# A change to a kernel

A Trainium2 kernel in Tile. Each change is traced through the code before it is run; then its result is given, and at the end why.

## The inputs

From the reference program:

~~~python
D_MODEL = 1024
BATCH = 1
SEQ = 1024
DEPTH = 1
N_MEM = 256
D_MIX = D_MODEL
RET_WIDTH = D_MIX // 2
RET_HEADS = 4
RET_HEAD_DIM = RET_WIDTH // RET_HEADS
POOL_WIDTH = D_MIX - RET_WIDTH
POOL_WINDOWS = (2, 4, 8, 16)
POOL_GROUP = POOL_WIDTH // len(POOL_WINDOWS)
IN_COLS = 4 * RET_WIDTH + POOL_WIDTH
CHUNK = 128
ROPE_BASE = 10000.0
XA_HEADS = 4
XA_HEAD_DIM = D_MODEL // XA_HEADS
D_FF = ((8 * D_MODEL // 3 + 255) // 256) * 256
CONV_WIDTH = 3
EPS = 1e-6
DEPTH_2 = 2
N_A_LAYERS = DEPTH_2 // 2
N_B_LAYERS = DEPTH_2 - N_A_LAYERS
HEAD_DIM = 128
GDN_HEADS = D_MODEL // HEAD_DIM
GDN_DK = HEAD_DIM
GDN_DV = HEAD_DIM
GDN_WIDTH = GDN_HEADS * HEAD_DIM
CONV_K = 4
CHUNK_2 = 64
FOX_HEADS = D_MODEL // HEAD_DIM
FOX_WIDTH = FOX_HEADS * HEAD_DIM
Q_BLOCK = 128
_drawn_inputs = setup_inputs
def setup_inputs(seed=0):
    out = dict(first_inputs(seed))
    for name, value in second_inputs(seed + 1).items():
        if name != "x":
            out[name + "_2"] = value
    return out
def setup_inputs(seed=0):
    import zlib
    import numpy as np
    out = dict(_drawn_inputs(seed))
    spreads = {}
    factors = {'ret_gn_g': 5.262,
     'xa_norm_g': 8.0,
     'mem_norm_g': 8.0,
     'ffn_norm_g': 3.037,
     'ffn_conv_b': 6.038,
     'kv_k_norm_2': 3.038,
     'fox_q_norm_2': 4.098}
    for name, (base, spread) in spreads.items():
        noise = np.random.default_rng([zlib.crc32(name.encode()), seed]).standard_normal(out[name].shape)
        drawn = base * np.exp(spread * noise) if base else spread * noise
        out[name] = __import__('jax').numpy.asarray(drawn.astype(out[name].dtype))
    for name, factor in factors.items():
        out[name] = (out[name] * factor).astype(out[name].dtype)
    return out
~~~

## The kernel

This version passes the check below. Parts that the changes do not touch are left out, as marked.

~~~python
import heapq
from contextlib import ExitStack, nullcontext
import numpy as np
import concourse.bass as bass
import concourse.tile as tile
from concourse import mybir
from concourse._compat import with_exitstack
F32 = mybir.dt.float32
F32R = mybir.dt.float32r
I32 = mybir.dt.int32
AF = mybir.ActivationFunctionType
ALU = mybir.AluOpType
# ... lines 13 to 16 left out
S = 1024
D = 1024
NKT = 8
# ... lines 20 to 26 left out
def _consts():
# ... lines 28 to 35 left out
    for h in range(4):
        lg = np.log1p(-(2.0 ** (-5.0 - h)))
        diff = p[None, :] - p[:, None]
        r[:, R_DMAT + h * 128:R_DMAT + (h + 1) * 128] = np.where(diff >= 0, np.exp(lg * np.maximum(diff, 0)), 0.0) * kscale
# ... lines 40 to 49 left out
for _n, _k in (("mix_norm_g", 8), ("ret_gn_g", 4), ("pool_scale", 4), ("xa_norm_g", 8), ("mem_norm_g", 8),
               ("ffn_norm_g", 8), ("final_norm_g", 8), ("gdn_pre_norm_2", 8), ("gdn_o_norm_2", 1),
               ("gdn_post_norm_2", 8), ("kv_norm_2", 8), ("kv_k_norm_2", 1), ("fox_pre_norm_2", 8),
               ("fox_q_norm_2", 1), ("ffn_conv_b", 44)):
    P1[_n] = (_o, _k)
    _o += _k
P1_COLS = _o
POOL_ORDER = (3, 2, 1, 0)
VZ = [("v", 0), ("z", 0), ("v", 1), ("v", 2), ("v", 3), ("z", 1), ("z", 2), ("z", 3)]
# ... lines 59 to 65 stand in the diff
        b.append((name, 0, 8, c0, 128, gain))
    for ft in range(8):
        full("xa_wkv", ft * 128)
    for cg in range(4):
        for half in range(2):
            b.append(("xa_wkv", half * 512, 4, 1024 + cg * 256, 256, None))
    for h in range(4):
        for part in (2, 3, 0, 1):
            full("w_in", part * 512 + h * 128)
# ... lines 75 to 77 left out
        for ft in range(8):
            full(name, ft * 128)
    for ft in range(4, 8):
# ... lines 81 to 84 left out
    for i, n in DOWN:
        for ft in range(8):
            b.append(("ffn_w_down", i * 128, n, ft * 128, 128, None))
# ... lines 88 to 92 left out
    for r0 in (0, 512):
        for cb in range(4):
            b.append(("gdn_w_out_2", r0, 4, cb * 256, 256, None))
    for ft in range(8):
# ... lines 97 to 103 left out
    for cg in range(4):
        for half in range(2):
            b.append(("fox_w_out_2", half * 512, 4, cg * 256, 256, None))
# ... lines 107 to 132 left out
T = dict(xw=6, nr0=2, nrm=2, gq0=10, gat0=1, gat1=3, gk1=1, gk2=7, gq=6, gq2=1, gk0=1, b0s=12, b1s=13, b0=12, b1=10,
# ... lines 134 to 138 left out
def tile_block(ctx, tc, t, out, dbg=None, stop=99):
    nc = tc.nc
    dbg = dbg or {}
    def dump(name, src, sub=None):
        if name in dbg:
            dst = dbg[name] if sub is None else sub(dbg[name])
            nc.sync.dma_start(out=dst, in_=src)
    mm = nc.tensor.matmul
    const = ctx.enter_context(tc.tile_pool(name="const", bufs=1))
    wp = ctx.enter_context(tc.tile_pool(name="wp", bufs=1))
    ab = ctx.enter_context(tc.tile_pool(name="ab", bufs=1))
    tiny = ctx.enter_context(tc.tile_pool(name="tiny", bufs=1))
    dram = ctx.enter_context(tc.tile_pool(name="dram", bufs=1, space=DRAM))
    ps_ctx = ctx.enter_context(ExitStack())
    psg = ps_ctx.enter_context(tc.tile_pool(name="psg", bufs=4, space=PSUM))
    psm = ps_ctx.enter_context(tc.tile_pool(name="psm", bufs=4, space=PSUM))
    def pg(shape=(128, 512)):
        return psg.tile(list(shape), F32, tag="g", name="g")
# ... lines 157 to 160 left out
    strict = cst[:, C_STRICT:C_TRI]
    tri = cst[:, C_TRI:C_NEG]
    par = const.tile([128, 3, 128], F32, name="par")
    warm = const.tile([128, 1], F32, name="warm")
    nc.vector.memset(warm, 0.0)
    nc.scalar.activation(out=warm, in_=warm, func=AF.Square)
    nc.sync.dma_start(out=par, in_=t["params"])
    def prm(name, k=0, n=1):
        o = P1[name][0] + k
# ... lines 170 to 177 stand in the diff
    wq = _blocks()
    wnext = [0, 0]
    wready, wdma = {}, {}
    held_back = {"ffn_w_up"}
    LOOK = 2
    def wload(i):
        _, _, nk, _, ncols, gain = wq[i]
        pool, bufs = (p0, 4) if i < 16 else (wp, 2)
        raw = pool.tile([128, nk, ncols], F32, tag="wraw", name="wraw", bufs=bufs)
        with tc.issue_after(wdma[i - 1].ins) if 0 < i < 20 else nullcontext():
            wdma[i] = nc.sync.dma_start(out=raw, in_=t["w_blocks"][i][:, :nk * ncols].rearrange("p (k c) -> p k c", k=nk))
        hi, lo = [wp.tile([128, nk, ncols], F32R, tag=nm, name=nm, bufs=3) for nm in ("whi", "wlo")]
        wsplit(hi, lo, raw, nk, gain)
        wready[i] = hi, lo
# ... lines 192 to 199 stand in the diff
        pair = wp.tile([128, 8, 2, n], F32R, tag="wpair", name="wpair")
        wsplit(pair[:, :, 0], pair[:, :, 1], raw, 8, gain)
        return pair
    def wtake(held=0):
        i = wnext[0]
        wnext[0] += 1
        wahead(i + LOOK + 1 - held)
        return wready.pop(i)
    def wahead(n):
        while wnext[1] < min(n, len(wq)) and wq[wnext[1]][0] not in held_back:
            wload(wnext[1])
            wnext[1] += 1
    def gemm_ft(consume, nk=NKT, act=None, order=None):
        whi, wlo = wtake()
        hi, lo = act or (ahi, alo)
        ps = [pg(), pg()]
        order = order or range(nk)
        for kt in order:
            for hf in range(2):
                c = slice(hf * 512, (hf + 1) * 512)
                mm(ps[hf], whi[:, kt, :], hi[kt][:, c], start=(kt == order[0]), stop=False)
                mm(ps[hf], whi[:, kt, :], lo[kt][:, c], start=False, stop=False)
            for hf in range(2):
                c = slice(hf * 512, (hf + 1) * 512)
# ... lines 224 to 231 stand in the diff
            if kt == 5 and mid is not None:
                mid()
            mm(ps, whi[:, kt], ahi[kt][:, c], start=(kt == 0), stop=False)
# ... lines 235 to 243 stand in the diff
                                                 op0=ALU.mult, op1=ALU.subtract)
    def rsqrt(y, ss, scale, eps):
        p, n = y.shape
        x = tiny.tile([p, n], F32, tag="rs_x", name="rs_x", bufs=4)
        a = tiny.tile([p, n], F32, tag="rs_a", name="rs_a", bufs=4)
        v = nc.vector
        v.tensor_scalar(x, ss, scale, eps, op0=ALU.mult, op1=ALU.add)
        v.tensor_scalar(y.bitcast(I32), x.bitcast(I32), -0.5, float(0x5F3759DF), op0=ALU.mult, op1=ALU.add)
        for _ in range(3):
# ... lines 253 to 260 left out
    up_d = dram.tile([AHEAD, 128, 2, 512], F32, name="up_d")
# ... lines 262 to 276 left out
        ps = pm((n, 128))
# ... lines 278 to 281 left out
    def token_sums(acc, n=8):
        ss = tiny.tile([128, 8], F32, tag="tsum", name="tsum", bufs=3)
        for a in range(0, n, 4):
            w = min(4, n - a)
            ps = pm((128, w, 128))
            for j in range(w):
                nc.tensor.transpose(ps[:, j], acc[:, (a + j) * 128:(a + j + 1) * 128], ident)
            nc.vector.tensor_reduce(out=ss[:, a:a + w], in_=ps, axis=AX.X, op=ALU.add)
        return ss[:, :n]
    def rope_tables(pool):
# ... lines 292 to 315 left out
        nc.scalar.activation(out=sinx, in_=ang, func=AF.Sin, scale=rc[:, R_SIGN:R_SIGN + 1])
        nc.scalar.activation(out=cos, in_=red, func=AF.Sin, scale=-1.0, bias=halfpi)
    rtc = ctx.enter_context(ExitStack())
# ... lines 319 to 324 left out
    with tc.tile_pool(name="p0", bufs=1, reuse_waits="tile") as p0:
# ... lines 326 to 332 left out
        def squares(acc, src, first, n):
            if first:
                nc.scalar.activation(out=acc, in_=src, func=AF.Square)
                return
            sq = p0.tile([128, n], F32, tag=f"sq{n}", name="sq", bufs=2)
            nc.scalar.activation(out=sq, in_=src, func=AF.Square)
            nc.gpsimd.tensor_tensor(acc, acc, sq, op=ALU.add)
        def load_mem(k):
            nc.sync.dma_start(out=memt[:, k:k + 2], in_=t["mem_t"][k * 128:(k + 2) * 128].rearrange("(k p) m -> p k m", p=128))
            for kt in (k, k + 1):
                last = split(mhi[:, kt], mlo[:, kt], memt[:, kt], scale=prm("mem_norm_g", kt))
            return last
        def load_x(kt):
            x = p0.tile([128, S], F32, tag="x", name="x", bufs=3)
            nc.sync.dma_start(out=x, in_=t["x_t"][kt * 128:(kt + 1) * 128])
            split(ahi[kt], alo[kt], x, scale=prm("mix_norm_g", kt))
            squares(xacc, x, kt == 0, S)
        def norm_of(acc, r, rb, n, row):
            rsqrt(r, token_sums(acc, n), 1.0 / D, EPS)
            to_rows(r, row, p0)
            nc.sync.dma_start(out=rb, in_=row.to_broadcast([128, n * 128]))
        kst = p0.tile([128, 8, 256], F32, name="kst")
        vst = p0.tile([128, 2, 1024], F32, name="vst")
        def wk_ft(ft):
            whi, wlo = wtake()
            ps = pg((128, 256))
# ... lines 359 to 363 left out
        def wv_cg(cg):
            ps = [pg((128, 256)), pg((128, 256))]
            for half in range(2):
                whi, wlo = wtake()
# ... lines 368 to 374 left out
            for b in range(2):
                nc.scalar.activation(out=vst[:, b, cg * 256:(cg + 1) * 256], in_=ps[b], func=AF.Copy, scale=rm[:, b:b + 1])
# ... lines 377 to 380 left out
        for ft in range(8):
# ... lines 382 to 392 left out
        for kt in range(8):
# ... lines 394 to 398 left out
        dump("kst", kst)
        dump("vst", vst)
        dump("h0", ahi[3].bitcast(F32))
    with tc.tile_pool(name="p1", bufs=1, reuse_waits="tile") as p1:
# ... lines 403 to 405 left out
        def rope(dst):
            def consume(hf, ps):
# ... lines 408 to 414 left out
            return consume
        def normed(dst, off):
            def consume(hf, ps):
                v.tensor_tensor(dst[:, off + hf * 512:off + (hf + 1) * 512], ps, rxb[:, hf * 512:(hf + 1) * 512], op=ALU.mult)
            return consume
        def ret_gemm(h):
            vT = p1.tile([128, S], F32, tag="vT", name="vT")
            gs = p1.tile([128, PAD + S], F32, tag="gs", name="gs", bufs=2)[:, PAD:]
            gemm_ft(lambda hf, ps: nc.scalar.copy(vT[:, hf * 512:(hf + 1) * 512], ps))
# ... lines 424 to 436 left out
        def retention(h, tiles):
# ... lines 438 to 445 left out
            for src, dst, sc in ((kT, kN, rc[:, R_ZETA + h:R_ZETA + h + 1]), (vT, vN, None)):
                for a in range(2):
                    ps = pm((128, 4, 128))
                    for j in range(4):
                        n = a * 4 + j
                        nc.tensor.transpose(ps[:, j], src[:, n * 128:(n + 1) * 128], ident)
                    if sc is None:
                        v.tensor_tensor(dst[:, a * 4:a * 4 + 4], ps,
                                        rx[:, a * 4:a * 4 + 4].unsqueeze(2).to_broadcast([128, 4, 128]), op=ALU.mult)
                    else:
                        nc.scalar.activation(out=dst[:, a * 4:a * 4 + 4], in_=ps, func=AF.Copy, scale=sc)
            st = p1.tile([128, 8, 128], F32, tag="vT", name="st")
            sT = p1.tile([128, 8, 128], F32, tag="sT", name="sT")
            for a in range(2):
# ... lines 460 to 469 left out
                for j in range(4):
                    n = a * 4 + j
                    if n == 0:
                        v.tensor_copy(st[:, 1], pk[:, 0])
# ... lines 474 to 478 left out
            for a in range(2):
# ... lines 480 to 487 left out
                sq = p1.tile([128, 512], F32, tag="m1", name="sq", bufs=2)
# ... lines 489 to 493 left out
            for a in range(2):
# ... lines 495 to 500 left out
                v.scalar_tensor_tensor(out=yraw[h][:, c], in0=ps.rearrange("p a b -> p (a b)"),
                                       scalar=prm("ret_gn_g", h), in1=gs[:, c], op0=ALU.mult, op1=ALU.mult)
        def pool_gemm(g):
# ... lines 504 to 508 left out
            while step < w:
# ... lines 510 to 516 left out
            v.scalar_tensor_tensor(out=pl[:, 16:], in0=cur[:, PAD + 16:], scalar=1.0 / w, in1=u[:, PAD + 16:],
                                   op0=ALU.mult, op1=ALU.subtract)
            v.tensor_tensor(pl[:, :16], cur[:, PAD:PAD + 16], cnt, op=ALU.mult)
            v.tensor_tensor(pl[:, :16], pl[:, :16], u[:, PAD:PAD + 16], op=ALU.subtract)
            split(plhi, pllo, pl)
            return plhi, pllo
        def pool_out(g, pl):
            for hf in range(2):
# ... lines 525 to 529 left out
                nc.scalar.activation(out=yraw[4 + g][:, c], in_=ps, func=AF.Copy, scale=prm("pool_scale", g))
# ... lines 531 to 534 left out
        raw = p1.tile([128, 4, 128], F32, tag="m1", name="pwraw", bufs=2)
        nc.sync.dma_start(out=raw, in_=t["pool_w"][0].rearrange("g c d -> c g d"))
        split(pwhi, pwlo, raw)
        for g in POOL_ORDER:
            pool_out(g, pool_gemm(g))
        for kt in (0, 1, 2, 3, 7, 6, 5, 4):
            for hf in range(2):
                c = slice(hf * 512, (hf + 1) * 512)
                split(ahi[kt][:, c], alo[kt][:, c], yraw[kt][:, c])
            dump("ycat", yraw[kt], lambda d: d[kt])
    rtc.close()
    res_ctx = ctx.enter_context(ExitStack())
    res = res_ctx.enter_context(tc.tile_pool(name="res", bufs=1, reuse_waits="tile"))
    def new_acc(tag="acc", pool=None):
        return (pool or res).tile([128, S], F32, tag=tag, name=tag)
    def add_square(acc, first, src, c, sq=None):
        if sq is None:
            sq = acc[:, c] if first else res.tile([128, 512], F32, tag="sq", name="sq", bufs=2)
        nc.scalar.activation(out=sq, in_=src, func=AF.Square)
        if not first:
            nc.gpsimd.tensor_tensor(acc[:, c], acc[:, c], sq, op=ALU.add)
    def row_bcast(dst, col):
        for a in range(2):
# ... lines 558 to 561 left out
            nc.scalar.copy(dst[:, a * 512:(a + 1) * 512], ps.rearrange("p a b -> p (a b)"))
    def norm_stat(acc, hf):
        ss = tiny.tile([128, 4], F32, tag="hss", name="hss", bufs=2)
        r = tiny.tile([128, 4], F32, tag="hr", name="hr", bufs=2)
        ps = pm((128, 4, 128))
        for j in range(4):
            nc.tensor.transpose(ps[:, j], acc[:, hf * 512 + j * 128:hf * 512 + (j + 1) * 128], ident)
        nc.vector.tensor_reduce(out=ss, in_=ps, axis=AX.X, op=ALU.add)
        rsqrt(r, ss, 1.0 / D, EPS)
        yield
        ps = pm((128, 4, 128))
        for j in range(4):
            mm(ps[:, j], r[:, j:j + 1].to_broadcast([128, 128]), ident, start=True, stop=True)
        yield ps.rearrange("p a b -> p (a b)")
    def residual_add(ft, hf, ps, acc, sq=None):
        c = slice(hf * 512, (hf + 1) * 512)
        nc.vector.tensor_tensor(xT[ft][:, c], ps, xT[ft][:, c], op=ALU.add)
        if acc is not None:
            add_square(acc, ft == 0, xT[ft][:, c], c, sq)
    def split_x(gain):
        for kt in range(8):
            for hf in range(2):
                c = slice(hf * 512, (hf + 1) * 512)
                last = split(ahi[kt][:, c], alo[kt][:, c], xT[kt][:, c], scale=gain[:, kt:kt + 1])
        return last
    acc = new_acc()
    xT = [res.tile([128, S], F32, tag=f"xT{i}", name=f"xT{i}") for i in range(8)]
    for ft in range(8):
        nc.sync.dma_start(out=xT[ft], in_=t["x_t"][ft * 128:(ft + 1) * 128])
        gemm_ft(lambda hf, ps: residual_add(ft, hf, ps, acc), order=(0, 1, 2, 3, 7, 6, 5, 4))
        dump("x1", xT[ft], lambda d: d[ft])
    if stop <= 1:
        return
    with tc.tile_pool(name="p3", bufs=1, reuse_waits="tile") as p3:
        for ft in range(4):
            nc.sync.dma_start(out=x1_d[ft], in_=xT[ft])
        split_x(prm("xa_norm_g", 0, 8))
        ss = token_sums(acc)
# ... lines 600 to 603 left out
        def xa_query(ft):
            q[ft] = [p3.tile([128, S], F32R, tag=nm, name=nm, bufs=3) for nm in ("qhi", "qlo")]
            def consume(hf, ps):
                c = slice(hf * 512, (hf + 1) * 512)
                split(q[ft][0][:, c], q[ft][1][:, c], ps)
            gemm_ft(consume)
        def xa_load(h):
            kv[h] = []
            raw = p3.tile([128, 2, 2, 256], F32, tag="phi", name="kvraw", bufs=2)
            for i, (nm, src) in enumerate((("k", kt_d[:, 2 * h:2 * h + 2]), ("v", v_d[:, :, h * 256:(h + 1) * 256]))):
                hi, lo = [p3.tile([128, 2, 256], F32R, tag=nm + o, name=nm + o, bufs=2) for o in ("hi", "lo")]
                nc.sync.dma_start(out=raw[:, i], in_=src)
                split(hi, lo, raw[:, i])
                kv[h] += [hi, lo]
        def xa_scores(h, hf):
            p = p3.tile([128, 4, 256], F32, tag="p", name="p", bufs=2)
            mx = tiny.tile([128, 4], F32, tag="mx", name="mx", bufs=2)
            sm = tiny.tile([128, 4], F32, tag="sm", name="sm", bufs=2)
            n0 = hf * 4
            khi, klo = kv[h][:2]
            for a in range(2):
# ... lines 625 to 634 left out
                nc.vector.tensor_reduce(out=mx[:, c2], in_=ps, axis=AX.X, op=ALU.max)
                nc.vector.scalar_tensor_tensor(out=mx[:, c2], in0=mx[:, c2], scalar=-1.0,
                                               in1=r16[:, n0 + a * 2:n0 + a * 2 + 2], op0=ALU.mult, op1=ALU.mult)
                for j in range(2):
                    i = a * 2 + j
                    nc.scalar.activation(out=p[:, i], in_=ps[:, j], func=AF.Exp, scale=r16[:, n0 + i:n0 + i + 1],
# ... lines 641 to 645 left out
        def xa_values(h, hf, p):
            phi, plo = [p3.tile([128, 2, 512], F32R, tag=nm, name=nm, bufs=2) for nm in ("phi", "plo")]
            for mb in range(2):
# ... lines 649 to 651 left out
                split(phi[:, mb], plo[:, mb], ps.rearrange("p a b -> p (a b)"))
            c = slice(hf * 512, (hf + 1) * 512)
            vhi, vlo = kv[h][2:]
            for fb in range(2):
                kt = 2 * h + fb
                ps = pg()
# ... lines 658 to 662 left out
                if kt < 4:
                    nc.scalar.copy(xT[kt][:, c], ps)
                else:
                    split(ahi[kt][:, c], alo[kt][:, c], ps)
# ... lines 667 to 669 left out
        ps = {}
        for h in range(4):
# ... lines 672 to 680 left out
            elif h == 2:
# ... lines 682 to 685 left out
                for kt in range(4):
                    for hf in range(2):
                        c = slice(hf * 512, (hf + 1) * 512)
                        split(ahi[kt][:, c], alo[kt][:, c], xT[kt][:, c])
                    nc.sync.dma_start(out=xT[kt], in_=x1_d[kt])
# ... lines 691 to 694 left out
        acc = new_acc()
        def xo_put(ft, hf, ps):
            residual_add(ft, hf, ps, acc)
            c = slice(hf * 512, (hf + 1) * 512)
            nc.sync.dma_start(out=x2_d[ft, :, c], in_=xT[ft][:, c])
        mano = ctx.enter_context(ExitStack())
        mano.enter_context(tc.manual_schedule(engines={mybir.EngineType.PE}))
        for ft in range(4):
            gemm_ft(lambda hf, ps: xo_put(ft, hf, ps))
        for ft in range(4, 7):
            half_ft(wtake(), 0, lambda hf, ps: xo_put(ft, hf, ps))
    gfp = const.tile([128, 8], F32, name="gfp")
    gf2 = const.tile([128, 8], F32, name="gf2")
    nc.vector.tensor_tensor(gf2, prm("final_norm_g", 0, 8), prm("final_norm_g", 0, 8), op=ALU.mult)
    nc.vector.tensor_tensor(gfp, prm("final_norm_g", 0, 8), prm("gdn_pre_norm_2", 0, 8), op=ALU.mult)
    v = nc.vector
    stc = ExitStack()
    stp = stc.enter_context(tc.tile_pool(name="stp", bufs=1, side="right", reuse_waits="tile"))
    op = {}
    for nm in ("B11", "B21", "T2"):
        op[nm] = [stp.tile([128, 4, 512], F32R, name=nm + x) for x in "hl"]
    for i, nm in enumerate(("T1", "T3", "B22", "T4")):
        op[nm] = [x[:, 2 * i:2 * i + 2].rearrange("p a (b c) -> p (a b) c", b=2) for x in (ahi_t, alo_t)]
    raws, units, ups = {}, {}, {}
    first_up = next(i for i, x in enumerate(wq) if x[0] == "ffn_w_up")
    h0, h1 = slice(0, 512), slice(512, 1024)
    def two():
        return stp.tile([128, 2, 512], F32, tag="two", name="two")
    def up_raw(n, pool, tag):
# ... lines 724 to 731 stand in the diff
        g.tensor_tensor(rv[:, 0], rg[:, 0], rv[:, 0], op=ALU.subtract)
        g.tensor_tensor(sm[:, 0], rv[:, 1], rv[:, 0], op=ALU.subtract)
        raws[j] = rg, rv, sm
    UNITS = [(0, j) for j in range(AHEAD)] + [(1, 0), (1, 1), (2, 0), (3, 0), (3, 1)]
    for j in range(2, AHEAD):
        UNITS += [(1, j)] + ([(3, j - 1)] if j > 2 else []) + [(2, j)]
    for j in range(AHEAD, NFF):
        UNITS += [(0, j), (1, j), (3, j - 1), (2, j)]
    UNITS.append((3, NFF - 1))
    made = [0]
    def up_make(n=1):
        for u, j in UNITS[made[0]:made[0] + n]:
            made[0] += 1
            hi, lo = units[u, j] = [wp.tile([128, 2, 4, 128], F32R, tag=nm, name=nm, bufs=3) for nm in ("whi", "wlo")]
            if u == 0 and j < AHEAD:
# ... lines 747 to 753 stand in the diff
            elif u == 2:
                split(hi[:, 0], lo[:, 0], rv[:, 0])
                if j == 0:
                    split(hi[:, 1], lo[:, 1], raws[1][1][:, 0])
            else:
                split(hi[:, 0], lo[:, 0], rg[:, 0])
                split(hi[:, 1], lo[:, 1], rv[:, 1])
                del raws[j]
            if u == 1:
                (nc.vector if j < 2 else nc.gpsimd).tensor_tensor(rg[:, 0], rg[:, 1], sm[:, 0], op=ALU.subtract)
    PROD = {1: ("B11", 0, 0), 2: ("B21", 0, 1), 3: ("B22", 3, 0), 4: ("T4", 3, 1), 5: ("T1", 1, 1), 6: ("T2", 1, 0),
            7: ("T3", 2, 0)}
# ... lines 766 to 771 stand in the diff
        more = {} if start else {"skip_group_check": True}
        for k in range(4):
            if k == 1 and mid is not None:
                mid()
            mm(ps, whi[:, k], hi[:, k], start=(start and k == 0), stop=False, **more)
            mm(ps, whi[:, k], lo[:, k], start=False, stop=False, **more)
# ... lines 778 to 872 stand in the diff
        v.scalar_tensor_tensor(out=c, in0=a[:, 1:1 + S], scalar=par[:, 1, 44 + j:45 + j], in1=c, op0=ALU.mult, op1=ALU.add)
        v.scalar_tensor_tensor(out=c, in0=a[:, 0:S], scalar=par[:, 1, j:j + 1], in1=c, op0=ALU.mult, op1=ALU.add)
        return c
    def new_a():
        a = p4.tile([128, 2 + S], F32, tag="a", name="a", bufs=4)
        nc.gpsimd.memset(a[:, :2], 0.0)
        return a
    def keep(nm, bufs, ps, more=None):
        x = p4.tile([128, 512], F32, tag=nm, name=nm, bufs=bufs)
        if more is None:
            nc.scalar.copy(x, ps)
        else:
            v.tensor_tensor(x, ps, more, op=ALU.add)
        return x
    def gates(j):
        u = ups[j]
        u["g"] = g = conv(j, u["ag"])
        nc.scalar.activation(out=g, in_=g, func=AF.Silu)
    def values(j):
        u = ups.pop(j)
        c = conv(NFF + j, u["av"])
        v.tensor_tensor(u["g"], u["g"], c, op=ALU.mult)
        nc.sync.dma_start(out=hid_d[j], in_=u["g"])
    def p12(j):
        u = ups[j] = {"X": pg(), "ag": new_a()}
        product(u["X"], 1, j, True)
        P1 = keep("P1", 1, u["X"])
        y = pg()
        product(y, 2, j, True)
        v.tensor_tensor(u["ag"][:, 2:514], y, P1, op=ALU.add)
    def p6(j, U2=None):
        if j >= AHEAD:
            u = ups[j]
            product(u["X"], 6, j, False)
            u["U2"] = keep("U2", 2, u["X"])
            return
        u = ups[j] = {}
        if U2 is None:
            U2 = p4.tile([128, 512], F32, tag="U2", name="U2", bufs=2)
            nc.sync.dma_start(out=U2, in_=up_d[j, :, 0])
        ps = pg()
        product(ps, 6, j, True)
        u["U2"] = U2
        v.tensor_tensor(U2, ps, U2, op=ALU.add)
    def p5(j):
        u = ups[j]
        if j < AHEAD:
            u["X"] = pg()
        product(u["X"], 5, j, j < AHEAD)
        u["W"] = keep("W", 2, u["X"], u["U2"] if j < AHEAD else None)
    def p7(j):
        u = ups[j]
        u["Y"] = pm()
        product(u["Y"], 7, j, True)
    def c22(j):
        u = ups[j]
        u["av"] = new_a()
        v.tensor_tensor(u["av"][:, 514:], u["Y"], u["W"], op=ALU.add)
    def p3(j):
        u = ups[j]
        product(u["X"], 3, j, False)
        if j < AHEAD:
            u["ag"] = new_a()
            nc.sync.dma_start(out=u["ag"][:, 2:514], in_=up_d[j, :, 1])
            v.tensor_tensor(u["ag"][:, 514:], u["X"], u["U2"], op=ALU.add)
        else:
            nc.scalar.copy(u["ag"][:, 514:], u["X"])
        gates(j)
    def p4_(j):
        u = ups[j]
# ... lines 943 to 948 stand in the diff
    for j in range(2):
        p6(j, both[:, j])
# ... lines 951 to 976 stand in the diff
            up_make()
        if j < NFF:
            p6(j)
            up_make()
        if j > 2:
            p3(j - 1)
        if j < NFF:
            p5(j)
        if j > 2:
            p4_(j - 1)
            up_make()
        if j < NFF:
            p7(j)
            c22(j)
            up_make()
    assert made[0] == len(UNITS)
    p4c.close()
    stc.close()
    for i in range(first_up, first_up + 2 * NFF):
        wdma[i] = wdma[first_up - 1]
    wnext[:] = [first_up + 2 * NFF] * 2
    res_ctx = ctx.enter_context(ExitStack())
    res = res_ctx.enter_context(tc.tile_pool(name="res", bufs=1, reuse_waits="tile"))
    res2 = res_ctx.enter_context(tc.tile_pool(name="res2", bufs=1, reuse_waits="tile"))
    acc, acc2 = new_acc(), new_acc("acc2", res2)
    xT = [res.tile([128, S], F32, tag=f"xT{i}", name=f"xT{i}") for i in range(8)]
    hpc = ExitStack()
    hp = hpc.enter_context(tc.tile_pool(name="hp", bufs=1, side="right", reuse_waits="tile"))
    def hidden(i, hi, lo):
        raw = hp.tile([128, S], F32, tag="hraw", name="hraw", bufs=3)
        nc.sync.dma_start(out=raw, in_=hid_d[i])
        split(hi, lo, raw)
    def down_last(ft, hf, ps):
        c = slice(hf * 512, (hf + 1) * 512)
        sq = None if ft == 0 else res.tile([128, 512], F32, tag="sq", name="sq", bufs=2)
        residual_add(ft, hf, ps, acc, sq)
        nc.sync.dma_start(out=x4_d[ft, :, c], in_=xT[ft][:, c])
        if ft == 0:
            nc.scalar.activation(out=acc2[:, c], in_=xT[0][:, c], func=AF.Square, scale=prm("final_norm_g"))
        else:
            v.scalar_tensor_tensor(out=acc2[:, c], in0=sq, scalar=gf2[:, ft:ft + 1], in1=acc2[:, c], op0=ALU.mult, op1=ALU.add)
    def six(first):
        tiles = [[hp.tile([128, S], F32R, tag=f"h{x}{k}", name=f"h{x}") for x in "hl"] for k in range(6)]
        for k, (hi, lo) in enumerate(tiles):
            if k == 3:
                wahead(wnext[0] + 3)
            hidden(first + k, hi, lo)
        return [x[0] for x in tiles], [x[1] for x in tiles]
    man = ExitStack()
    man.enter_context(tc.manual_schedule(engines={mybir.EngineType.SP}))
    wahead(wnext[0] + 2)
    g1 = six(0)
    for ft in range(8):
        nc.sync.dma_start(out=xT[ft], in_=x2_d[ft])
        gemm_ft(lambda hf, ps: residual_add(ft, hf, ps, None), nk=6, act=g1)
        hidden(6 + ft, ahi[ft], alo[ft])
    g3 = six(14)
    for ft in range(8):
        gemm_ft(lambda hf, ps: residual_add(ft, hf, ps, None))
    for k in (6, 7):
# ... lines 1037 to 1044 stand in the diff
        dump("x3", xT[ft], lambda d: d[ft])
    if stop <= 3:
        return
    ps_ctx.close()
    psx = ctx.enter_context(ExitStack())
    psm = psx.enter_context(tc.tile_pool(name="psm2", bufs=6, space=PSUM, reuse_waits="tile"))
    psg = psx.enter_context(tc.tile_pool(name="psg2", bufs=2, space=PSUM, reuse_waits="tile"))
    side = []
    clock = [0, 0]
    def spawn(gen, delay=0):
        clock[1] += 1
        heapq.heappush(side, (clock[0] + delay, clock[1], gen))
    def tick(limit=None):
        while side and side[0][0] <= clock[0]:
            _, k, gen = heapq.heappop(side)
            d = next(gen, None)
            if d is not None:
# ... lines 1062 to 1065 left out
    def drain():
        while side:
# ... lines 1068 to 1071 left out
    def gemm_half(w, hf, consume, kts, cols=None, bank=pg, po=None, part=(0, 8)):
# ... lines 1073 to 1076 left out
        for i, kt in list(enumerate(kts))[slice(*part)]:
            mm(po, whi[:, i, cs], ahi[kt][:, c], start=(i == 0), stop=False)
            mm(po, whi[:, i, cs], alo[kt][:, c], start=False, stop=False)
            mm(po, wlo[:, i, cs], ahi[kt][:, c], start=False, stop=(i == len(kts) - 1))
            if i % 2 == 1 and i < len(kts) - 1:
                step()
        if consume is None:
            return po
        consume(hf, po)
        step()
    K8 = list(range(8))
    def gemm_full(put, bank=pg):
        w = wtake()
        for hf in range(2):
            gemm_half(w, hf, put, K8, bank=bank)
    def gemm_few(w, hf, n, bank=pg):
        c = slice(hf * 512, (hf + 1) * 512)
        ps = bank()
        for kt in range(8):
            both = w[:, kt].rearrange("p a b -> p (a b)")
            if kt % 2 == 0:
                mm(ps[:2 * n], both, ahi[kt][:, c], start=(kt == 0), stop=False)
                mm(ps[:n], w[:, kt, 0], alo[kt][:, c], start=False, stop=False)
            else:
                mm(ps[:n], w[:, kt, 0], alo[kt][:, c], start=False, stop=False)
                mm(ps[:2 * n], both, ahi[kt][:, c], start=False, stop=(kt == 7))
# ... lines 1103 to 1106 left out
        ps = pm((128, 4, 2, n))
# ... lines 1108 to 1113 left out
    p6c, r0c, atc, prep = [ctx.enter_context(ExitStack()) for _ in range(4)]
    r0 = r0c.enter_context(tc.tile_pool(name="r0", bufs=1, side="right", reuse_waits="tile"))
    p5c = ExitStack()
    p5 = p5c.enter_context(tc.tile_pool(name="p5", bufs=1, side="right", reuse_waits="tile"))
# ... lines 1118 to 1123 left out
    def ab_half(hf):
        ps = gemm_few(wab, hf, 16, pm)
        abT[hf] = p5.tile([32, 512], F32, tag="abT", name="abT", bufs=2)
        nc.scalar.copy(abT[hf], ps)
        step()
    psk = [[None] * 2 for _ in range(2)]
    w = wtake()
    for hf in range(2):
        ab_half(hf)
        psk[0][hf] = gemm_half(w, hf, None, K8)
    st = p5.tile([128, 16], F32, name="st")
    abc = r0.tile([128, 8, 16], F32, name="abc")
    def norms():
        nonlocal normed
        v.tensor_scalar(st[:, :8], token_sums(acc), 1.0 / D, EPS, op0=ALU.mult, op1=ALU.add)
        s2 = token_sums(acc2)
        v.tensor_scalar(s2, s2, 1.0 / D, None, op0=ALU.mult)
        v.scalar_tensor_tensor(out=st[:, 8:], in0=st[:, :8], scalar=EPS, in1=s2, op0=ALU.mult, op1=ALU.add)
        rsqrt(rft, st, 1.0, 0.0)
# ... lines 1143 to 1150 left out
    w = wtake()
    for hf in range(2):
        psk[1][hf] = gemm_half(w, hf, None, K8, bank=pm)
    w = wtake()
    psk1 = gemm_half(w, 0, None, K8, bank=pm)
    while not normed:
        step()
    p5c.close()
    res_ctx.close()
    pat = atc.enter_context(tc.tile_pool(name="pat", bufs=1, side="right", reuse_waits="tile"))
    p7 = prep.enter_context(tc.tile_pool(name="p7", bufs=1, side="right", reuse_waits="tile"))
    xa, *sp = [p7.tile([128, 8, 8], F32, name=nm) for nm in ("xa", "sp0", "sp1", "sp2")]
# ... lines 1163 to 1166 left out
    ghi, glo = [p7.tile([128, 8, 8], F32R, name=nm) for nm in ("ghi", "glo")]
    p7.tile([128, 2, 4, 128], F32R, tag="rg", name="rg", bufs=2)
    for nm in ("e", "at"):
        p7.tile([128, 8, 128], F32, tag=nm, name=nm)
# ... lines 1171 to 1176 left out
    def softplus(dst, x, tmp):
        e, w, l = tmp
        v.scalar_tensor_tensor(out=e, in0=x, scalar=-1.0, in1=x, op0=ALU.mult, op1=ALU.max)
        nc.scalar.activation(out=e, in_=e, func=AF.Exp, scale=-1.0)
# ... lines 1181 to 1188 left out
    def gates():
# ... lines 1190 to 1194 left out
        nc.scalar.activation(out=bt, in_=abh[:, 8:16], func=AF.Exp, scale=-1.0)
# ... lines 1196 to 1198 left out
        split(ghi, glo, gcol["g"])
# ... lines 1200 to 1203 left out
        ps = pm((128, 2, 64))
# ... lines 1205 to 1209 left out
    def conv_taps(c, ci, a):
        nc.scalar.activation(out=c, in_=a[:, 3:], func=AF.Copy, scale=par[:, 2, 92 + ci:93 + ci])
        for tap, col in ((2, par[:, 2, 68 + ci:69 + ci]), (1, par[:, 2, 44 + ci:45 + ci]), (0, par[:, 1, 88 + ci:89 + ci])):
            v.scalar_tensor_tensor(out=c, in0=a[:, tap:tap + S], scalar=col, in1=c, op0=ALU.mult, op1=ALU.add)
    def conv_in(pool, bufs=2):
# ... lines 1215 to 1217 left out
    def conv_put(a):
        def consume(hf, ps):
            v.tensor_tensor(a[:, 3 + hf * 512:3 + (hf + 1) * 512], ps, rtb[:, hf * 512:(hf + 1) * 512], op=ALU.mult)
        return consume
    def row_sums(ss, src, dst=None):
        for a in range(2):
            ps = pm((128, 4, 128))
            for j in range(4):
                n = a * 4 + j
                nc.tensor.transpose(ps[:, j], src[:, n * 128:(n + 1) * 128], ident)
            if dst is not None:
                kt = p7.tile([128, 4, 128], F32, tag="kt", name="kt", bufs=2)
                v.tensor_copy(kt, ps)
                nc.sync.dma_start(out=dst[a * 4:a * 4 + 4].rearrange("n s d -> s n d"), in_=kt)
            for j in range(4):
                sq = p7.tile([128, 128], F32, tag="sq", name="sq", bufs=1)
                nc.scalar.activation(out=sq, in_=ps[:, j], func=AF.Square, accum_out=ss[:, a * 4 + j:a * 4 + j + 1])
    kqs, es = {}, {}
    def gdn_k(h, a):
# ... lines 1237 to 1240 left out
        for x in range(2):
            s4 = slice(x * 4, x * 4 + 4)
            rg = p7.tile([128, 2, 4, 128], F32R, tag="rg", name="rg", bufs=2)
            for j in range(4):
                nc.scalar.activation(out=rg[:, 0, j], in_=tri, func=AF.Copy, scale=ghi[:, h, x * 4 + j:x * 4 + j + 1].bitcast(F32))
            v.tensor_tensor(rg[:, 1], tri.unsqueeze(1).to_broadcast([128, 4, 128]),
# ... lines 1247 to 1249 left out
            mm(ps, strict_r, rg[:, 0], start=True, stop=False)
            mm(ps, strict_r, rg[:, 1], start=False, stop=True)
# ... lines 1252 to 1261 left out
        for n in range(8):
            nc.scalar.activation(out=e[:, n], in_=e[:, n], func=AF.Copy, scale=b[:, n:n + 1])
        v.tensor_copy(gcol["kd"][:, h], e[:, :, 127])
    def gdn_q(h, a):
        kq, e = kqs.pop(h), es.pop(h)
# ... lines 1267 to 1273 left out
        at = p7.tile([128, 8, 128], F32, tag="at", name="at")
# ... lines 1275 to 1288 left out
    def solve_base(g4):
        A, X, T = [p7.tile([128, 32, 32], F32, tag=nm, name=nm) for nm in ("A", "X", "T")]
# ... lines 1291 to 1302 left out
    def solve_rest(h):
# ... lines 1304 to 1312 left out
        ps = pm((128, 8, 32))
# ... lines 1314 to 1319 left out
        ps = pm((128, 8, 32))
# ... lines 1321 to 1327 left out
        lo, hi = slice(0, 64), slice(64, 128)
        yield T["sr3"]
        ps = pm((128, 8, 64))
# ... lines 1331 to 1334 left out
        ps = pm((128, 8, 64))
# ... lines 1336 to 1354 left out
    def z_put(h, pool, tag="z"):
        def consume(hf, ps):
# ... lines 1357 to 1396 left out
    def gdn_loop(g):
# ... lines 1398 to 1402 left out
            at = lp.tile([128, 4, 128], F32, tag="at", name="at", bufs=2)
# ... lines 1404 to 1434 left out
        for n in range(8):
# ... lines 1436 to 1438 left out
            W = lp.tile([128, 4, 128], F32, tag="W", name="W")
# ... lines 1440 to 1480 left out
            sq = lp.tile([128, 128], F32, tag="sq", name="sq")
# ... lines 1482 to 1497 left out
        for hf in range(2):
# ... lines 1499 to 1524 left out
    lp = lpc.enter_context(tc.tile_pool(name="lp", bufs=1, reuse_waits="tile"))
# ... lines 1526 to 1537 left out
    for hf in range(2):
# ... lines 1539 to 1544 left out
    py = pyc.enter_context(tc.tile_pool(name="py", bufs=1, side="right", reuse_waits="tile"))
    yT = [py.tile([128, S], F32, tag=f"y{i}", name=f"y{i}") for i in range(8)]
    acys = [py.tile([128, 512], F32, name=f"acy{hf}") for hf in range(2)]
    def out_put(ft, add):
        def consume(hf, ps):
# ... lines 1550 to 1554 left out
            acc = acys[hf]
# ... lines 1556 to 1558 left out
            sq = py.tile([128, 512], F32, tag="sq", name="sq")
# ... lines 1560 to 1574 left out
        begun.append((w, gemm_half(w, 1, None, K8, bank=pg if i < 2 else pm, part=(0, 4))))
    while len(ended) < 2:
        step()
    for ft in range(8):
# ... lines 1579 to 1585 left out
    p9 = p9c.enter_context(tc.tile_pool(name="p9", bufs=1, side="right", reuse_waits="tile"))
    def col_sums(dst, acc):
        ps = pm((128, 4, 128))
# ... lines 1589 to 1592 left out
    def post(hf, acy):
# ... lines 1594 to 1601 left out
        for ft in range(6):
# ... lines 1603 to 1606 left out
        rb = p9.tile([128, 512], F32, tag="rb", name="rb", bufs=2)
        ps = pm((128, 4, 128))
# ... lines 1609 to 1622 left out
        for ft in range(8):
# ... lines 1624 to 1640 left out
    for ft in range(8):
# ... lines 1642 to 1656 left out
        return pool.tile(list(shape), dt, tag=tag or name, name=name or tag, **({"bufs": bufs} if bufs else {}))
# ... lines 1658 to 1664 left out
    def fox_kq(kind, h):
        raw = ft_([128, S], F32, tag="raw", name="raw", bufs=2)
        ss = ft_([128, 8], F32, tag="fss", name="fss", bufs=2)
        def stat(hf, sq):
# ... lines 1669 to 1684 left out
            hi, lo = hilo(kind, h)
# ... lines 1686 to 1692 left out
        def consume(hf, ps):
            sq = ft_([128, 512], F32, tag="sq", name="sq", bufs=3)
# ... lines 1695 to 1698 left out
    def fox_v(h):
        hi, lo = hilo("v", h)
# ... lines 1701 to 1709 left out
        def consume(hf, ps):
            raw = ft_([128, 512], F32, tag="sq", name="vraw", bufs=3)
# ... lines 1712 to 1714 left out
    def fox_z(h):
        tag = {4: "qh0", 5: "ql0", 6: "kh0", 7: "fk"}.get(h)
        def consume(hf, ps):
# ... lines 1718 to 1839 left out
        ps = pm((128, 2, 64))
# ... lines 1841 to 1858 left out
        ps = gemm_few(wf, hf, 8)
# ... lines 1860 to 1865 left out
    for w, put in first:
# ... lines 1867 to 1874 left out
    for w, put in first:
# ... lines 1876 to 1882 left out
    def fox_head(h, kinds):
        for kind in kinds:
            put = fox_v(h) if kind == "v" else fox_kq(kind, h)
# ... lines 1886 to 1888 left out
    def fox_gate(h):
        put = fox_z(h)
        w = wtake()
        for hf in range(2):
# ... lines 1893 to 1907 left out
        for hf in range(2):
# ... lines 1909 to 1980 left out
~~~

## The check

Each version is built for the chip and then run in the instruction-level simulator with its race detector on. The run must end, and the outputs must be finite and agree with the reference within bounds. A version can fail by a data race, a semaphore race, a deadlock, NaN or inf, wrong values, a read of memory that it has not written, or a refusal by the build. The simulator fills memory that was never written with NaN and refuses most reads of bytes that still belong to an earlier tile. Tile gives a tile its slot at its first write; tiles of one tag take their slots in the order in which the code first writes them, while other ready work may be reordered; a deadlock over slots is found when the kernel is built. The race detector takes semaphore waits and drains, with what follows from them, as order. Queue order serves between TensorE's matmuls and transposes, except in the row-tile case below; on another engine it does not order a compute instruction's write after an earlier compute instruction's read, whatever the distance. It also counts as data races, when nothing orders them, two engines on one PSUM bank and 32-partition quadrant, reads included; two matmuls from different row tiles of one tiling mode into one bank and quadrant; and two Pool instructions in which different Q7 cores both read or both write the same 16 partitions, the cores being counted from each operand's start partition. A wait on an engine's compute instruction covers its earlier compute instructions. Most reads of SBUF or PSUM bytes last written under another tensor's name are refused, padding included.

## Change 1, to the kernel above

~~~diff
--- before.py
+++ after.py
@@ -59,7 +59,7 @@
 Z_IN = {2: (0,), 3: (1,), 4: (2,), 5: (3,)}
 Z_END = (4, 7, 5, 6)
 DOWN = ((0, 6), (6, 8), (14, 8))
-AHEAD = 6
+AHEAD = 10
 def _blocks():
     b = []
     def full(name, c0, gain=None):
@@ -170,8 +170,8 @@
         return par[:, 0, o:o + n]
     ahi_t = ab.tile([128, NKT, S], F32R, name="ahi_t")
     alo_t = ab.tile([128, NKT, S], F32R, name="alo_t")
-    ahi = [ahi_t[:, kt, :] for kt in range(NKT)]
-    alo = [alo_t[:, kt, :] for kt in range(NKT)]
+    ahi = ahi_ = [ahi_t[:, kt, :] for kt in range(NKT)]
+    alo = alo_ = [alo_t[:, kt, :] for kt in range(NKT)]
     alog = const.tile([128, 8], F32, name="alog")
     dtb = const.tile([128, 8], F32, name="dtb")
     fb = const.tile([128, 8], F32, name="fb")
@@ -192,8 +192,7 @@
     def wsplit(hi, lo, raw, nk, gain):
         if gain is not None:
             nc.gpsimd.tensor_tensor(raw, raw, prm(gain, 0, nk).unsqueeze(2).to_broadcast(list(raw.shape)), op=ALU.mult)
-        nc.scalar.copy(hi, raw)
-        nc.vector.tensor_sub(lo, raw, hi.bitcast(F32))
+        split(hi, lo, raw)
     def few_load(name, n, gain=None):
         raw = wp.tile([128, 8, n], F32, tag="wraw", name="fraw", bufs=2)
         nc.sync.dma_start(out=raw, in_=t[name].rearrange("p (k c) -> p k c", k=8))
@@ -224,8 +223,9 @@
                 mm(ps[hf], wlo[:, kt, :], hi[kt][:, c], start=False, stop=(kt == order[-1]))
         for hf in range(2):
             consume(hf, ps[hf])
-    def half_ft(w, hf, consume, mid=None):
+    def half_ft(w, hf, consume, mid=None, act=None):
         whi, wlo = w
+        ahi, alo = act or (ahi_, alo_)
         c = slice(hf * 512, (hf + 1) * 512)
         ps = pg()
         for kt in range(8):
@@ -235,9 +235,18 @@
             mm(ps, whi[:, kt], alo[kt][:, c], start=False, stop=False)
             mm(ps, wlo[:, kt], ahi[kt][:, c], start=False, stop=(kt == 7))
         consume(hf, ps)
+    late_ones = None
+    def late():
+        while late_ones:
+            lo, src, hi = late_ones.pop()
+            nc.vector.tensor_sub(lo, src, hi.bitcast(F32))
     def split(hi, lo, src, scale=None):
         if scale is None:
             a = nc.scalar.copy(hi, src)
+            if late_ones is not None:
+                late()
+                late_ones.append((lo, src, hi))
+                return
             return a, nc.vector.tensor_sub(lo, src, hi.bitcast(F32))
         a = nc.scalar.activation(out=hi, in_=src, func=AF.Copy, scale=scale)
         return a, nc.vector.scalar_tensor_tensor(out=lo, in0=src, scalar=scale, in1=hi.bitcast(F32),
@@ -724,8 +733,10 @@
         raw = pool.tile([128, 2, 4, 128], F32, tag=tag, name="r" + tag, bufs=2)
         nc.sync.dma_start(out=raw, in_=t["w_blocks"][n].rearrange("p (h k c) -> p h k c", h=2, k=4))
         return raw
-    def up_load(j):
-        rg, rv = up_raw(first_up + 2 * j, wp, "wraw"), up_raw(first_up + 2 * j + 1, stp, "rv")
+    def up_get(j):
+        raws[j] = up_raw(first_up + 2 * j, wp, "wraw"), up_raw(first_up + 2 * j + 1, stp, "rv")
+    def up_sums(j):
+        rg, rv = raws[j]
         sm = stp.tile([128, 2, 4, 128], F32, tag="sm", name="sm")
         g = nc.vector if j < 2 else nc.gpsimd
         g.tensor_tensor(sm[:, 1], rv[:, 0], rv[:, 1], op=ALU.add)
@@ -747,7 +758,8 @@
                 split(hi, lo, up_raw(first_up + 2 * j, wp, "wraw"))
                 continue
             if j not in raws:
-                up_load(j)
+                up_get(j)
+                up_sums(j)
             rg, rv, sm = raws[j]
             if u < 2:
                 split(hi, lo, (rg, sm)[u])
@@ -766,6 +778,7 @@
     def product(ps, n, j, start, mid=None):
         nm, u, half = PROD[n]
         hi, lo = op[nm]
+        late()
         if (n, j) == (7, 1):
             j, half = 0, 1
         whi, wlo = [x[:, half] for x in units[u, j]]
@@ -778,95 +791,6 @@
             mm(ps, wlo[:, k], hi[:, k], start=False, stop=(k == 3), **more)
     def put(nm, k, x):
         split(op[nm][0][:, k], op[nm][1][:, k], x)
-    xo = lambda ft: lambda hf, ps: xo_put(ft, hf, ps)
-    man = ExitStack()
-    man.enter_context(tc.manual_schedule(engines={mybir.EngineType.DVE, mybir.EngineType.Activation, mybir.EngineType.Pool}))
-    half_ft(wtake(), 0, xo(7))
-    stat = norm_stat(acc, 0)
-    rb = two()[:, 0]
-    held = []
-    def put_later(nm, k, x):
-        nc.scalar.copy(op[nm][0][:, k], x)
-        late()
-        held.append((op[nm][1][:, k], x, op[nm][0][:, k]))
-    def late():
-        while held:
-            lo, x, hi = held.pop()
-            v.tensor_sub(lo, x, hi.bitcast(F32))
-    def b1(k):
-        v.scalar_tensor_tensor(out=xT[k][:, h0], in0=xT[k][:, h0], scalar=prm("ffn_norm_g", k), in1=rb, op0=ALU.mult, op1=ALU.mult)
-        put_later("B11" if k < 4 else "B21", k % 4, xT[k][:, h0])
-    def diff(k):
-        nc.scalar.activation(out=xT[k][:, h1], in_=xT[k][:, h1], func=AF.Copy, scale=prm("ffn_norm_g", k))
-        v.scalar_tensor_tensor(out=xT[k][:, h1], in0=xT[k + 4][:, h1], scalar=prm("ffn_norm_g", k + 4), in1=xT[k][:, h1],
-                               op0=ALU.mult, op1=ALU.subtract)
-    def first_norm():
-        nc.scalar.copy(rb, next(stat))
-        b1(0)
-        b1(1)
-    half_ft(wtake(), 1, xo(4), lambda: next(stat))
-    half_ft(wtake(), 1, xo(5), first_norm)
-    up_make()
-    b1(2)
-    b1(3)
-    late()
-    half_ft(wtake(), 1, xo(6), lambda: b1(4))
-    up_make()
-    b1(5)
-    b1(6)
-    diff(0)
-    half_ft(wtake(), 1, xo(7), lambda: b1(7))
-    late()
-    up_make()
-    for ft in range(8):
-        dump("x2", xT[ft], lambda d: d[ft])
-    stat = norm_stat(acc, 1)
-    rb1 = acc[:, h0]
-    def t2(k):
-        v.tensor_tensor(xT[k][:, h1], xT[k][:, h1], rb1, op=ALU.mult)
-        v.tensor_tensor(xT[k][:, h0], xT[k][:, h1], xT[k][:, h0], op=ALU.add)
-        put_later("T2", k, xT[k][:, h0])
-    def norms2():
-        for k in range(4):
-            b22 = xT[k + 4][:, h1]
-            v.scalar_tensor_tensor(out=b22, in0=b22, scalar=prm("ffn_norm_g", k + 4), in1=rb1, op0=ALU.mult, op1=ALU.mult)
-            t1 = res.tile([128, 512], F32, tag="sq", name="t1", bufs=2)
-            v.tensor_tensor(t1, b22, xT[k][:, h0], op=ALU.subtract)
-            put_later("T1", k, t1)
-        late()
-    def ahead(j, mid=None):
-        X, y, st = pg(), pg(), two()
-        product(X, 1, j, True)
-        nc.scalar.copy(st[:, 0], X)
-        if j == 1:
-            nc.scalar.copy(rb1, next(stat))
-        product(y, 2, j, True, mid)
-        v.tensor_tensor(st[:, 1], y, st[:, 0], op=ALU.add)
-        nc.sync.dma_start(out=up_d[j], in_=st)
-    ahead(0, lambda: next(stat))
-    for k in (1, 2, 3):
-        diff(k)
-    up_make()
-    ahead(1)
-    up_make()
-    t2(0)
-    t2(1)
-    ahead(2)
-    up_make()
-    t2(2)
-    t2(3)
-    late()
-    ahead(3)
-    for k in range(4):
-        put("T3", k, xT[k][:, h1])
-    up_make()
-    ahead(4)
-    up_make()
-    ahead(5)
-    up_make()
-    norms2()
-    for k in range(4):
-        put("B22", k, xT[k + 4][:, h1])
     def conv(j, a):
         c = p4.tile([128, S], F32, tag="c", name="c", bufs=3)
         nc.scalar.activation(out=c, in_=a[:, 2:], func=AF.Identity, scale=par[:, 2, j:j + 1], bias=prm("ffn_conv_b", j))
@@ -943,6 +867,94 @@
         product(u["Y"], 4, j, False)
         v.tensor_tensor(u["av"][:, 2:514], u["Y"], u["U2"], op=ALU.add)
         values(j)
+    xo = lambda ft: lambda hf, ps: xo_put(ft, hf, ps)
+    man = ExitStack()
+    man.enter_context(tc.manual_schedule(engines={mybir.EngineType.DVE, mybir.EngineType.Activation, mybir.EngineType.Pool}))
+    half_ft(wtake(), 0, xo(7))
+    stat = norm_stat(acc, 0)
+    rb = two()[:, 0]
+    late_ones = []
+    def b1(k):
+        v.scalar_tensor_tensor(out=xT[k][:, h0], in0=xT[k][:, h0], scalar=prm("ffn_norm_g", k), in1=rb, op0=ALU.mult, op1=ALU.mult)
+        put("B11" if k < 4 else "B21", k % 4, xT[k][:, h0])
+    def diff(k):
+        nc.scalar.activation(out=xT[k][:, h1], in_=xT[k][:, h1], func=AF.Copy, scale=prm("ffn_norm_g", k))
+        v.scalar_tensor_tensor(out=xT[k][:, h1], in0=xT[k + 4][:, h1], scalar=prm("ffn_norm_g", k + 4), in1=xT[k][:, h1],
+                               op0=ALU.mult, op1=ALU.subtract)
+    def first_norm():
+        nc.scalar.copy(rb, next(stat))
+        b1(0)
+        b1(1)
+    half_ft(wtake(), 1, xo(4), lambda: next(stat))
+    half_ft(wtake(), 1, xo(5), first_norm)
+    up_make()
+    b1(2)
+    b1(3)
+    late()
+    half_ft(wtake(), 1, xo(6), lambda: b1(4))
+    up_make()
+    b1(5)
+    b1(6)
+    late()
+    half_ft(wtake(), 1, xo(7), lambda: b1(7))
+    up_make()
+    late()
+    for ft in range(8):
+        dump("x2", xT[ft], lambda d: d[ft])
+    stat = norm_stat(acc, 1)
+    rb1 = acc[:, h0]
+    def t2(k):
+        v.tensor_tensor(xT[k][:, h1], xT[k][:, h1], rb1, op=ALU.mult)
+        v.tensor_tensor(xT[k][:, h0], xT[k][:, h1], xT[k][:, h0], op=ALU.add)
+        put("T2", k, xT[k][:, h0])
+    def norm2(k):
+        b22 = xT[k + 4][:, h1]
+        v.scalar_tensor_tensor(out=b22, in0=b22, scalar=prm("ffn_norm_g", k + 4), in1=rb1, op0=ALU.mult, op1=ALU.mult)
+        t1 = res.tile([128, 512], F32, tag="sq", name="t1", bufs=2)
+        v.tensor_tensor(t1, b22, xT[k][:, h0], op=ALU.subtract)
+        put("T1", k, t1)
+    def ahead(j, mid=None):
+        X, y, st = pg(), pg(), two()
+        product(X, 1, j, True)
+        nc.scalar.copy(st[:, 0], X)
+        if j == 1:
+            nc.scalar.copy(rb1, next(stat))
+        product(y, 2, j, True, mid)
+        v.tensor_tensor(st[:, 1], y, st[:, 0], op=ALU.add)
+        nc.sync.dma_start(out=up_d[j], in_=st)
+    ahead(0, lambda: next(stat))
+    for k in range(4):
+        diff(k)
+    up_make()
+    ahead(1)
+    t2(0)
+    up_make()
+    ahead(2)
+    t2(1)
+    up_make()
+    t2(2)
+    ahead(3)
+    t2(3)
+    up_make()
+    for k in range(4):
+        put("T3", k, xT[k][:, h1])
+    ahead(4)
+    for k in range(4):
+        norm2(k)
+        if k == 1:
+            ahead(5)
+            up_make()
+    for j in range(6, AHEAD):
+        for k in ((0, 1) if j == 6 else (2, 3) if j == 7 else ()):
+            put("B22", k, xT[k + 4][:, h1])
+        if j > 7:
+            up_sums(j - 8)
+        if j in (7, 8):
+            up_get(j - 7)
+        ahead(j)
+        up_make()
+    up_make()
+    late()
     both = two()
     for j in range(2):
         nc.sync.dma_start(out=both[:, j], in_=up_d[j, :, 0])
@@ -951,26 +963,32 @@
     for j in range(2):
         p7(j)
     up_make()
-    for j in range(2):
-        ups[j]["X"] = pg()
-        product(ups[j]["X"], 5, j, True)
-    up_make()
     for k in range(4):
         v.tensor_tensor(xT[k + 4][:, h0], xT[k + 4][:, h0], xT[k][:, h0], op=ALU.subtract)
         put("T4", k, xT[k + 4][:, h0])
+    for j in range(2):
+        X, W = pg(), xT[j][:, h1]
+        ups[j]["X"] = X
+        product(X, 5, j, True)
+        v.tensor_tensor(W, X, ups[j]["U2"], op=ALU.add)
+        v.tensor_tensor(W, ups[j]["Y"], W, op=ALU.add)
+        nc.sync.dma_start(out=up_d[j, :, 0], in_=W)
+    up_make()
+    up_make()
+    late()
+    late_ones = None
+    man.close()
     res_ctx.close()
     p4c = ExitStack()
     p4 = p4c.enter_context(tc.tile_pool(name="p4", bufs=1, reuse_waits="tile"))
     for j in range(2):
-        ups[j]["W"] = keep("W", 2, ups[j]["X"], ups[j]["U2"])
-        c22(j)
-    up_make()
+        ups[j]["av"] = new_a()
+        nc.sync.dma_start(out=ups[j]["av"][:, 514:], in_=up_d[j, :, 0])
     for j in range(2):
         p3(j)
     for j in range(2):
         p4_(j)
     up_make()
-    man.close()
     for j in range(2, NFF + 1):
         if AHEAD <= j < NFF:
             p12(j)
@@ -1037,8 +1055,11 @@
         hidden(14 + k, ahi[k], alo[k])
     man.close()
     g3 = g3[0] + ahi[6:], g3[1] + alo[6:]
-    for ft in range(8):
+    for ft in range(7):
         gemm_ft(lambda hf, ps: down_last(ft, hf, ps), act=g3)
+    w = wtake()
+    for hf in range(2):
+        half_ft(w, hf, lambda hf, ps: down_last(7, hf, ps), act=g3)
     split_x(gfp)
     hpc.close()
     for ft in range(8):
~~~

### Trace

1. The hunks, in order.
 - `AHEAD` goes 6 to 10, so `up_d` grows in DRAM and UNITS starts with ten (0, j).
 - `ahi_`/`alo_` become second names for the lists.
 - `wsplit` goes through `split`.
 - `half_ft` takes `act`.
 - `late_ones` and `late()` become common, and a plain `split` defers its `tensor_sub` while `late_ones` is a list.
 - `up_load` is cut into `up_get` (tags `wraw`, `rv`) and `up_sums` (tag `sm`).
 - `product` calls `late()`.
 - The up-projection prologue moves below `conv`..`p4_` and is reordered, with ahead(6..9), early `up_get`, and `up_sums` inside a loop.
 - W and the c22 sum of j=0,1 go through `xT[j][:, h1]` and `up_d[j, :, 0]`.
 - `man.close()` moves up.
 - The last down block becomes two `half_ft`.

2. `half_ft` and names. Would `ahi, alo = act or (ahi_, alo_)` read unbound locals? `ahi_` and `alo_` are enclosing names bound at the lists, so no. For ft=7, `g3[0] + ahi[6:]` gives eight entries and half_ft's loop covers eight.

3. Weights split in deferred mode. Can `half_ft`, which has no `late()`, multiply a wlo whose sub is not traced yet? `late_ones = []` comes after the first xo(7) take. With that block as n, its take has loaded up to n+2. The take of n+1 (xo(4)) loads n+3 (xo(6)'s weights), whose sub is pending. The take of n+2 loads n+4, and that split's own `late()` flushes n+3. `first_norm` then calls b1(0), whose `put` flushes n+4. Blocks n+3 and n+4 are used only after this. It closes.

4. `put` and its sources. Each split does copy hi, flush the older entry, append, so at most one entry is pending. b1(7) may be the pending one after the last half_ft; `up_make()` flushes it and `late()` flushes the raw's. t2(k) does not rewrite `xT[k][:, h0]` afterwards, and `product` flushes before its matmuls. The values survive.

5. Numbering the `up_make` calls.
 - #1 to #3 follow the xo(5), xo(6) and xo(7) halves: (0,0), (0,1), (0,2).
 - #4 follows ahead(0), #5 ahead(1), #6 ahead(2), #7 ahead(3): (0,3) to (0,6).
 - #8 follows ahead(5): (0,7).
 - Loop j=6 gives #9 = (0,8); j=7 gives #10 = (0,9); j=8 gives #11 = (1,0); j=9 gives #12 = (1,1).
 - The call after the loop is #13 = (2,0).
 Each ahead(j) finds (0, j) made: ahead(9) uses #10. `whi`/`wlo` have three slots: (0,9) takes that of (0,6) after ahead(6), and (1,0) that of (0,7) after ahead(7). This holds.

6. `wraw`, two slots. First writes run raw(0,7), raw(0,8), rg0, raw(0,9), rg1. rg0 stays until (3,0), and rg1 needs raw(0,9) free. Its last reader is a deferred sub traced at ahead(8)'s `late()`. Before that sub on DVE stands `up_sums(0)`, which needs rg0 and rv0, not rg1. The load of rg1 is on the sync queue, so nothing waits in a ring here.

7. `sm`: `sm = stp.tile([128, 2, 4, 128], F32, tag="sm", name="sm")` in a pool with `bufs=1`, so one slot. Who reads sm0, and when, against the first write of sm1?
 - j=8: `up_sums(0)` writes sm0 on `nc.vector` (j < 2). ahead(8) follows. #11 handles (1,0): j=0 is in `raws`, so `split(hi, lo, (rg, sm)[u])` is split(hi, lo, sm0). `late_ones` is a list, so it traces the ScalarE copy of sm0, flushes the older entry, appends `(lo, sm0, hi)` and returns. Then `tensor_tensor(rg[:, 0], rg[:, 1], sm[:, 0])` reads sm0 on VectorE.
 - j=9: no `put`, since the tuple is `()` for j above 7. `if j > 7: up_sums(j - 8)` calls `up_sums(1)`, which takes a new `sm` tile and writes `sm[:, 1]` on `nc.vector`, again as j < 2.
 - Only afterwards does ahead(9) reach `product`, whose `late()` traces `tensor_sub(lo, sm0, hi)` on VectorE.

8. Does anything flush between #11 and `up_sums(1)`? `late()` is called from `split`, `product` and the bare calls. After the append, the rest of (1,0) is the one `tensor_tensor`; the loop head of j=9 then goes straight into `up_sums(1)`, which is three tensor_tensors without a split. No flush lies there.

9. Could the order be turned round? The section is under `tc.manual_schedule(engines={DVE, Activation, Pool})`, and `man.close()` comes only after the `T4` puts and the two `up_make()`. VectorE therefore keeps the written order: first write of sm1, then the sub reading sm0. sm1's first write needs the single `sm` slot, which sm0 gives up only after all its accessors, the sub among them. The sub stands behind that write on the same in-order engine. Each waits for the other.

10. Could the pending entry refer to something other than sm0? `(rg, sm)[u]` with u=1 is `sm`, unpacked from `raws[0]`, and the list stores that tile. The former code traced the sub inside (1,0), before sm1 existed.

11. Remaining places. `both = two()` reuses the one `two` slot after ahead(9)'s store, which is not a deferred read. The loop writes `up_d[j, :, 0]` after `both` was loaded from it, a tracked dependence. `W = xT[j][:, h1]` overwrites T3's source; the T3 puts were flushed long before, by product(…, 1, 4). `X` and `W` add reads one PSUM and one SBUF operand, legal on VectorE. The deferred T4 sub is flushed by the products, with `late()` before `late_ones = None`. Nothing here ranks earlier.

12. Weighing. The single-slot `sm` ring at j=9 depends on no timing: it follows from the code order under the manual schedule and would be met while the kernel is built. The detailed semantics of `manual_schedule` are not printed, which leaves a little doubt. The forecast is a deadlock over the `sm` slot, between `up_sums(1)` and the deferred sub of unit (1,0).

Verdict before the run: it deadlocks (chance of passing: 8 in 100).

### Result

The version deadlocked.

~~~text
DeadlockException: Deadlock detected!
Tile rrv_5658 (needed by I-5659, InstDMACopy from kernel.py::734) is waiting for a slot of tag 'rv' of pool 'stp' (bufs=2); all of that tag's slots are held by rrv_5415, rrv_5459.
Tile rwraw_5656 (needed by I-5657, InstDMACopy from kernel.py::734) is waiting for a slot of tag 'wraw' of pool 'wp' (bufs=2); all of that tag's slots are held by rwraw_5413, rwraw_5457.
Tile sm_5496 (needed by I-5497, InstTensorTensor from kernel.py::742) is waiting for a slot of tag 'sm' (without tag= or offset=, a tile's tag is its name) of pool 'stp' (bufs=1); all of that tag's slots are held by sm_5453.
Tile two_5542 (needed by I-5543, InstDMACopy from kernel.py::960) is waiting for a slot of tag 'two' (without tag= or offset=, a tile's tag is its name) of pool 'stp' (bufs=1); all of that tag's slots are held by two_5502.
If the tiles on a line above must be live at the same time, raise bufs= for their tag or give some of them another tag.
  line 1998, in kernel: with tile.TileContext(nc, schedule_with_timeline_sim=True) as tc:
~~~

## Trying a fix

Step 9 found this fault. sm_5496, needed by I-5497, is the tile of `up_sums(1)`; sm_5453, from `up_sums(0)`, holds the one `sm` slot. The `two`, `rv` and `wraw` lines follow. The pending `tensor_sub` must precede each new `sm`; flushing inside `up_sums` covers both callers.

~~~diff
--- before.py
+++ after.py
@@ -737,4 +737,5 @@
         raws[j] = up_raw(first_up + 2 * j, wp, "wraw"), up_raw(first_up + 2 * j + 1, stp, "rv")
     def up_sums(j):
+        late()
         rg, rv = raws[j]
         sm = stp.tile([128, 2, 4, 128], F32, tag="sm", name="sm")
~~~

The sub of unit (1,0) now stands before the first write of the second `sm` tile, and its other readers already do. The load of rg1 needs only the sub of raw(0,9), flushed in ahead(8). The call in (1,2) flushes the rv1 sub early; once `late_ones` is None it does nothing. No space is added. A second ring or a race in the moved prologue may have been hidden, but the slot counts for `whi`, `rv` and `two` close. Chance of passing: 85 in 100.

The patched version passed the check.

The run confirms that no deadlock is left; on a chip the patched version was not run. The patch cures the fault, at the price of fixed early places for two other subtractions. "must precede each new `sm`" is too wide: in `up_sums(0)` the pending one reads raw(0,9), in unit (1,2) `rv` of j=1. So "flushed in ahead(8)" is false after the patch: `up_sums(0)` flushes it. A `late()` before `up_sums(j - 8)` would also serve.

## Why change 1 failed

A slot is freed only after all accessors of its tile; the rule comes from Tile's release per tile, and the message shows the slot still held. Before the change, `split` inside `up_make` traced the copy and its `tensor_sub` together, and `up_load` ran there too, so the reads of one `sm` tile were traced before the next was written.

On a chip. The build stops while the instructions are being ordered, so no program exists and nothing reaches a chip.

The trace in hindsight. The forecast was right. Steps 7 to 9 decided it: the single `sm` slot, no flush between `up_make` number 11 and `up_sums(1)`, and VectorE held in written order. One detail of step 7 is loose: at (1, 0) there is no older entry to flush, since `ahead(8)` had already traced the subtraction of raw(0,9), as step 6 says; nothing rests on it. Step 9 rested on unprinted behaviour of `manual_schedule`, which step 12 admitted; the deadlock bears it out. The `wraw` and `rv` lines of the message do not contradict step 6: they likely concern the later loads for j=2, blocked by the stuck VectorE. The patched version passed with one added `late()`.

To carry over. When a change defers a read of a tile to a later call, check on an engine held in written order that the deferred read is traced before the first write that takes that tile's slot, and before anything on that engine that waits for such a write. With one slot that is the first write of the next tile of the tag; with more slots it may be a later one.
